# A change to a kernel

A Trainium2 kernel in Tile for eight cores. Each change is traced through the code before it is run; then its result is given, and at the end why.

## The inputs

From the reference program:

~~~python
D_MODEL = 2048
BATCH = 1
SEQ = 1024
DEPTH = 1
MIX_WIDTH = D_MODEL
DA_HEADS = 8
DA_HEAD_DIM = 64
DA_WIDTH = DA_HEADS * 2 * DA_HEAD_DIM
GDN_HEADS = 8
GDN_HEAD_DIM = 128
GDN_WIDTH = GDN_HEADS * GDN_HEAD_DIM
CONV_K = 4
GDN_CHUNK = 64
Q_BLOCK = 128
REL_BUCKETS = 32
REL_MAX_DIST = 128
RMS_EPS = 1e-6
NEG_INF = -1e30
IN_COLS = 4 * DA_WIDTH + 4 * GDN_WIDTH + 2 * GDN_HEADS
kernel_name = "hymba_diffattn_gdn_hybrid"
_drawn_inputs = setup_float32
def setup_float32(seed: int = 0) -> dict:
    key = jax.random.key(0)
    ks = jax.random.split(key, 16)
    f32 = jnp.float32
    x = jax.random.normal(ks[0], (BATCH, SEQ, D_MODEL), f32)
    norm_w = 1.0 + 0.02 * jax.random.normal(ks[1], (DEPTH, D_MODEL), f32)
    w_in = jax.random.normal(ks[2], (DEPTH, D_MODEL, IN_COLS), f32) * (D_MODEL ** -0.5)
    w_out = jax.random.normal(ks[3], (DEPTH, MIX_WIDTH, D_MODEL), f32) * (MIX_WIDTH ** -0.5)
    lambda_q1 = 0.1 * jax.random.normal(ks[4], (DEPTH, DA_HEAD_DIM), f32)
    lambda_k1 = 0.1 * jax.random.normal(ks[5], (DEPTH, DA_HEAD_DIM), f32)
    lambda_q2 = 0.1 * jax.random.normal(ks[6], (DEPTH, DA_HEAD_DIM), f32)
    lambda_k2 = 0.1 * jax.random.normal(ks[7], (DEPTH, DA_HEAD_DIM), f32)
    da_subln_w = 1.0 + 0.02 * jax.random.normal(ks[8], (DEPTH, 2 * DA_HEAD_DIM), f32)
    rel_bias = 0.5 * jax.random.normal(ks[9], (REL_BUCKETS, DA_HEADS), f32)
    conv_w = jax.random.normal(ks[10], (DEPTH, CONV_K, 3 * GDN_WIDTH), f32) * (CONV_K ** -0.5)
    a_log = jnp.log(jax.random.uniform(ks[11], (DEPTH, GDN_HEADS), f32, 1.0, 16.0))
    dt_bias = 0.1 * jax.random.normal(ks[12], (DEPTH, GDN_HEADS), f32)
    gdn_norm_w = 1.0 + 0.02 * jax.random.normal(ks[13], (DEPTH, GDN_HEAD_DIM), f32)
    final_norm_w = 1.0 + 0.02 * jax.random.normal(ks[14], (D_MODEL,), f32)
    return {"x": x, "norm_w": norm_w, "w_in": w_in, "w_out": w_out,
            "lambda_q1": lambda_q1, "lambda_k1": lambda_k1, "lambda_q2": lambda_q2, "lambda_k2": lambda_k2,
            "da_subln_w": da_subln_w, "rel_bias": rel_bias, "conv_w": conv_w, "a_log": a_log,
            "dt_bias": dt_bias, "gdn_norm_w": gdn_norm_w, "final_norm_w": final_norm_w}
def setup_float32(seed=0):
    import zlib
    import numpy as np
    out = dict(_drawn_inputs(seed))
    spreads = {}
    factors = {'norm_w': 3.085,
     'lambda_k1': 5.876,
     'lambda_q2': 6.25,
     'da_subln_w': 8.0,
     'dt_bias': 8.0,
     'gdn_norm_w': 8.0,
     'final_norm_w': 2.785}
    for name, (base, spread) in spreads.items():
        noise = np.random.default_rng([zlib.crc32(name.encode()), seed]).standard_normal(out[name].shape)
        drawn = base * np.exp(spread * noise) if base else spread * noise
        out[name] = __import__('jax').numpy.asarray(drawn.astype(out[name].dtype))
    for name, factor in factors.items():
        out[name] = (out[name] * factor).astype(out[name].dtype)
    return out
def setup_inputs():
    return {k: jnp.asarray(v).astype(jnp.bfloat16) for k, v in setup_float32(0).items()}
~~~

## The kernel

This version passes the check below. Parts that the changes do not touch are left out, as marked.

~~~python
import math
import numpy as np
import ml_dtypes
# ... lines 4 to 10 stand in the diff
ACT = mybir.ActivationFunctionType
AX = mybir.AxisListType
T = 1024
D = 2048
KT = 16
NB = 8
EPS = 1e-6
# ... lines 18 to 24 stand in the diff
        "w_out": (None, None, CORES),
        "rel_bias": (None, CORES),
        "a_log": (None, CORES),
        "dt_bias": (None, CORES),
        "final_norm_w": (CORES,),
    }
def _bucket(n):
    n = np.maximum(n, 0)
    large = 16 + (np.log(np.maximum(n, 16).astype(np.float32) / np.float32(16)) / np.float32(math.log(128 / 16)) * np.float32(16)).astype(np.int32)
    large = np.minimum(large, 31)
    return np.where(n < 16, n, large)
def _consts():
    p = np.arange(128)
    ident = np.eye(128, dtype=np.float32)
# ... lines 39 to 53 left out
def kernel(tc, ins, outs):
# ... lines 55 to 57 left out
    w_out = ins["w_out"][0, :, :]
# ... lines 59 to 61 left out
    cb_d = nc.inline_tensor(cb_np, name="cb_const")
    oh_d = nc.inline_tensor(oh_np, name="oh_const")
    rb_d = nc.dram_tensor("rb_scratch", [1, 1152], BF)
    pid = nc.partition_id()
    import contextlib
    es = contextlib.ExitStack()
    with es:
        const = es.enter_context(tc.sbuf_pool(name="const", bufs=1))
        big = es.enter_context(tc.sbuf_pool(name="big", bufs=1))
        wk = es.enter_context(tc.sbuf_pool(name="wk", bufs=2))
        pst = es.enter_context(tc.psum_pool(name="pst", bufs=2))
        ees = contextlib.ExitStack()
        early = ees.enter_context(tc.sbuf_pool(name="early", bufs=1))
        wv = w_in.rearrange("(k p) c -> p k c", p=128)
        xv = x.rearrange("(b p) d -> p b d", p=128)
        wg = early.tile([128, KT, 384], BF, name="wg")
# ... lines 78 to 112 stand in the diff
        nc.scalar.dma_start(out=vrow[29:30, :], in_=ins["gdn_norm_w"][:, :])
        nc.scalar.dma_start(out=cf[:], in_=cf_d[:, :])
        lamv = const.tile([128, 4, 64], BF, name="lamv")
        for i, n in enumerate(("lambda_q1", "lambda_k1", "lambda_q2", "lambda_k2")):
            nc.scalar.dma_start(out=lamv[:, i, :], in_=ins[n][0:1, :].to_broadcast([128, 64]))
        ad = const.tile([128, 2], BF, name="ad")
        nc.scalar.dma_start(out=ad[:, 0:1], in_=ins["a_log"][:, :].to_broadcast([128, 1]))
        nc.scalar.dma_start(out=ad[:, 1:2], in_=ins["dt_bias"][:, :].to_broadcast([128, 1]))
        fw = const.tile([128, 256], BF, name="fw")
        nc.scalar.dma_start(out=fw[:], in_=ins["final_norm_w"][:].unsqueeze(0).to_broadcast([128, 256]))
        rbt = const.tile([33, 1], BF, name="rbt")
        nc.vector.memset(rbt[:], MASKED)
# ... lines 125 to 174 stand in the diff
            nc.vector.tensor_tensor_reduce(lj[:], lamv[:, 2 * i, :], lamv[:, 2 * i + 1, :], 1.0, 0.0, ALU.mult, ALU.add, lam[:, i:i + 1])
        nc.scalar.activation(lam[:, 0:2], lam[:, 0:2], ACT.Exp)
        nc.vector.tensor_tensor(lam[:, 2:3], lam[:, 1:2], lam[:, 0:1], ALU.subtract)
        nc.vector.tensor_scalar(lam[:, 2:3], lam[:, 2:3], -LAMBDA_INIT, None, ALU.add)
        rbrow = const.tile([1, 1152], BF, name="rbrow")
        for c in range(3):
            rps = pst.tile([1, 384], F32, name="rps", tag="t")
            nc.tensor.matmul(rps[:], lhsT=rbt[:], rhs=oht[:, c * 384:(c + 1) * 384], start=True, stop=True)
            nc.scalar.copy(rbrow[:, c * 384:(c + 1) * 384], rps[:])
        nc.sync.dma_start(out=rb_d[:, :], in_=rbrow[:])
        biast = big.tile([128, T], BF, name="biast")
        src = rb_d[:, :]
        biasr = early.tile([128, T], BF, name="biasr")
        nc.sync.dma_start(out=biasr[:], in_=bass.AP(src.tensor, 0, [[1, 128], [1, T]]))
        for h in range(2):
# ... lines 190 to 204 stand in the diff
        beta = const.tile([128, NB], F32, name="beta")
        sp = const.tile([128, 4, NB], F32, name="sp")
        gdec = const.tile([128, NB], F32, name="gdec")
        nc.scalar.activation(ea[:], ad[:, 0:1], ACT.Exp)
        nc.scalar.activation(beta[:], ab[:, :, 0], ACT.Exp, scale=-1.0)
        nc.vector.tensor_scalar(beta[:], beta[:], 1.0, None, ALU.add)
        nc.vector.reciprocal(beta[:], beta[:])
        nc.vector.tensor_scalar(sp[:, 0, :], ab[:, :, 1], dtb[:], None, ALU.add)
        nc.vector.tensor_scalar(sp[:, 1, :], sp[:, 0, :], 0.0, None, ALU.max)
        nc.scalar.activation(sp[:, 2, :], sp[:, 0, :], ACT.Abs)
        nc.scalar.activation(sp[:, 2, :], sp[:, 2, :], ACT.Exp, scale=-1.0)
        nc.scalar.activation(sp[:, 3, :], sp[:, 2, :], ACT.Ln, bias=1.0)
        nc.vector.tensor_tensor(gdec[:], sp[:, 1, :], sp[:, 3, :], ALU.add)
# ... lines 218 to 251 stand in the diff
                nc.tensor.matmul(gr_ps[:, c, :], lhsT=onesf, rhs=gu[:], start=True, stop=True)
            nc.vector.tensor_copy(glast[:, h * 4:h * 4 + 4], gr_ps[:, :, 127])
            md = early.tile([128, 4, 128], F32, name="md")
            nc.vector.tensor_tensor(md[:], causal.unsqueeze(1).to_broadcast([128, 4, 128]), gr_ps[:], ALU.subtract)
            nc.scalar.activation(eG[:, h * 4:h * 4 + 4, :], gr_ps[:], ACT.Exp)
            for c in range(4):
                nc.scalar.activation(Dm[:, h * 4 + c, :], md[:, c, :], ACT.Exp, bias=gcol[:, h * 4 + c:h * 4 + c + 1])
        expg = const.tile([128, NB], F32, name="expg")
        egl = const.tile([128, NB], F32, name="egl")
        kdf = const.tile([128, NB], F32, name="kdf")
        bge = const.tile([128, NB], F32, name="bge")
        nc.scalar.activation(expg[:], gcol[:], ACT.Exp)
        nc.scalar.activation(egl[:], glast[:], ACT.Exp)
# ... lines 265 to 270 stand in the diff
        for nm, i, sc in (("k", 1, rqk[:, 1, :]), ("q", 0, rqk[:, 0, :]), ("v", 2, beta[:])):
            tp = pst.tile([128, NB, 128], BF, name="tpk", tag="t")
            for c in range(NB):
                nc.tensor.transpose(tp[:, c, :], qkvs[i][:, c * 128:(c + 1) * 128], ident)
            o = big.tile([128, NB, 128], BF, name=f"tok_{nm}")
            nc.vector.tensor_tensor(o[:], tp[:], bcn(sc), ALU.mult)
            tok[nm] = o
        kh, qh, vb = tok["k"], tok["q"], tok["v"]
        hT = {}
        for nm in ("k", "q"):
            tp = pst.tile([128, NB, 128], BF, name="tph", tag="t")
            for c in range(NB):
                nc.tensor.transpose(tp[:, c, :], tok[nm][:, c, :], ident)
            o = big.tile([128, NB, 128], BF, name=f"hT_{nm}")
            nc.scalar.copy(o[:], tp[:])
# ... lines 286 to 299 stand in the diff
            def gp(dt=F32):
# ... lines 301 to 308 stand in the diff
                    nc.tensor.matmul(ps[:, c, :], lhsT=lhs[:, c, :], rhs=rhs[:, c, :], start=True, stop=True)
                return ps
            def tr4(a):
                ps = gp(BF)
                for c in range(4):
                    nc.tensor.transpose(ps[:, c, :], a[:, c, :], ident)
                return ps
            def ev(nm, ps, eng):
                o = st(nm)
                if eng == "a":
                    nc.scalar.copy(o[:], ps[:])
                else:
                    nc.vector.tensor_copy(o[:], ps[:])
                return o
            def evadd(nm, ps, a):
                o = st(nm)
                nc.vector.tensor_tensor(o[:], ps[:], a[:], ALU.add)
# ... lines 326 to 332 stand in the diff
            for i, c in enumerate(cs):
                nc.tensor.matmul(kk[:, i, :], lhsT=khT[:, c, :], rhs=khT[:, c, :], start=True, stop=True)
            N = st("N")
            for i, c in enumerate(cs):
                nc.vector.scalar_tensor_tensor(N[:, i, :], kk[:, i, :], nbeta[:, c:c + 1], Dm[:, c, :], ALU.mult, ALU.mult)
            for i, c in enumerate(cs):
                nc.tensor.matmul(qk[:, i, :], lhsT=qhT[:, c, :], rhs=khT[:, c, :], start=True, stop=True)
            qkm = st("qkm")
            nc.vector.tensor_tensor(qkm[:], qk[:], Dm[:, g * 4:g * 4 + 4, :], ALU.mult)
            qkt_ps = tr4(qkm)
            nc.scalar.copy(qkT[:, g * 4:g * 4 + 4, :], qkt_ps[:])
            NT = ev("NT", tr4(N), "a")
            N0, N0T = mask("N0", N, masks[0]), mask("N0T", NT, masksT[0])
            NlT = [None] + [mask(f"N{l}T", NT, masksT[l]) for l in (1, 2, 3)]
            idb = ident.unsqueeze(1).to_broadcast([128, 4, 128])
            Y = st("Y0")
            nc.vector.tensor_tensor(Y[:], N0T[:], idb, ALU.add)
            P, PT = N0, N0T
            for lv in range(3):
# ... lines 352 to 356 left out
                Y = evadd("Y", mm4(P, Y), Y)
            X = ev("X", tr4(Y), "a")
            for l in (1, 2, 3):
                C = ev("C", mm4(NlT[l], X), "a")
                if l < 3:
                    Xn = evadd("Xn", mm4(Y, C), X)
                    Y = evadd("Y", mm4(C, Y), Y)
                    X = Xn
                else:
                    ps = mm4(C, Y)
                    nc.vector.tensor_tensor(YT[:, g * 4:g * 4 + 4, :], ps[:], Y[:], ALU.add)
            ps = gp()
            for i, c in enumerate(cs):
                nc.tensor.matmul(ps[:, i, :], lhsT=kbg[:, c, :], rhs=YT[:, c, :], start=True, stop=True)
            nc.scalar.mul(nwT[:, g * 4:g * 4 + 4, :], ps[:], -1.0)
        qT = big.tile([128, T], BF, name="qT")
        kTt = big.tile([128, T], BF, name="kTt")
        for s, dst in ((0, qT), (1, kTt)):
# ... lines 375 to 392 stand in the diff
            nc.scalar.activation(th[:], ps[:, 128:384], ACT.Tanh, scale=hr[:, b:b + 1])
            gzt = big.tile([128, 256], BF, name=f"gz{b}")
# ... lines 395 to 410 stand in the diff
            nc.gpsimd.tensor_scalar(s1[:, 0:1], s1[:, 0:1], 1.0 / 128, EPS, ALU.mult, ALU.add)
            nc.gpsimd.tensor_tensor(s1[:, 1:2], s1[:, 0:1], neghalf[:, 0:1], ALU.pow)
            nc.gpsimd.tensor_tensor(s1[:, 1:2], s1[:, 1:2], hr[:, b:b + 1], ALU.mult)
            og = wk.tile([128, 128], BF, name="og")
# ... lines 415 to 514 stand in the diff
~~~

## The check

Each version is built for the chip and then run in the instruction-level simulator with its race detector on. The run must end, and the outputs must be finite and agree with the reference within bounds. A version can fail by a data race, a semaphore race, a deadlock, NaN or inf, wrong values, a read of memory that it has not written, or a refusal by the build. The simulator fills memory that was never written with NaN and refuses most reads of bytes that still belong to an earlier tile. Tile gives a tile its slot at its first write; tiles of one tag take their slots in the order in which the code first writes them, while other ready work may be reordered; a deadlock over slots is found when the kernel is built. The race detector takes semaphore waits and drains, with what follows from them, as order. Queue order serves between TensorE's matmuls and transposes, except in the row-tile case below; on another engine it does not order a compute instruction's write after an earlier compute instruction's read, whatever the distance. It also counts as data races, when nothing orders them, two engines on one PSUM bank and 32-partition quadrant, reads included; two matmuls from different row tiles of one tiling mode into one bank and quadrant; and two Pool instructions in which different Q7 cores both read or both write the same 16 partitions, the cores being counted from each operand's start partition. A wait on an engine's compute instruction covers its earlier compute instructions. Most reads of SBUF or PSUM bytes last written under another tensor's name are refused, padding included.

## Change 1, to the kernel above

~~~diff
--- before.py
+++ after.py
@@ -4,7 +4,6 @@
 import concourse.bass as bass
 import concourse.tile as tile
 from concourse import mybir
-from concourse.kernels.custom_comms.mesh import tile_mesh_allgather_device
 BF = mybir.dt.bfloat16
 F32 = mybir.dt.float32
 ALU = mybir.AluOpType
@@ -18,7 +17,9 @@
 LAMBDA_INIT = 0.8 - 0.6 * math.exp(-0.3 * 0)
 CORES = ("core_a", "core_b", "hbm")
 GROUPS = [list(range(8))]
-NPIECE = 4
+KL = 4
+NXP = (16 - KL) // 4
+PIECES = [(0, 1), (2, 3), (4, 5), (6,), (7,)]
 MASKED = -1e30
 def input_shard_spec():
     return {
@@ -78,35 +79,45 @@
         wqk = early.tile([128, KT, 256], BF, name="wqk")
         wx = big.tile([128, KT, 384], BF, name="wx")
         wab = early.tile([128, KT, 16], BF, name="wab")
-        xT = [big.tile([128, T], BF, name=f"xT{k}") for k in range(KT)]
-        def wsec(dst, col, sec, k0, k1):
-            nc.sync.dma_start(out=dst[:, k0:k1, col * 128:(col + 1) * 128], in_=wv[:, k0:k1, bass.ds(pid * 128 + sec * 1024, 128)])
+        xT = [big.tile([128, T], BF, name=f"xT{k}") for k in range(KL)]
+        xg = [big.tile([128, 8, 4, 128], BF, name=f"xg{j}") for j in range(NXP)]
+        xo = early.tile([128, D], BF, name="xo")
+        xTo = early.tile([128, KT, 128], BF, name="xTo")
+        def xrhs(kt, h):
+            if kt < KL:
+                return xT[kt][:, h * 512:(h + 1) * 512].rearrange("p (a b) -> p a b", a=4)
+            return xg[(kt - KL) // 4][:, h * 4:(h + 1) * 4, (kt - KL) % 4, :]
+        def xblk(kt, b):
+            if kt < KL:
+                return xT[kt][:, b * 128:(b + 1) * 128]
+            return xg[(kt - KL) // 4][:, b, (kt - KL) % 4, :]
+        def wsec(dst, col, sec, k0, k1, eng=None):
+            (eng or nc.sync).dma_start(out=dst[:, k0:k1, col * 128:(col + 1) * 128], in_=wv[:, k0:k1, bass.ds(pid * 128 + sec * 1024, 128)])
         cb = const.tile([128, 11 * 128], BF, name="cb")
         ident = cb[:, 0:128]
         onesb = cb[:, 128:256]
         masks = [cb[:, 256 + i * 128:384 + i * 128] for i in range(4)]
+        masksT = [cb[:, 768 + i * 128:896 + i * 128] for i in range(4)]
         flip = cb[:, 1280:1408]
-        masksT = [cb[:, 768 + i * 128:896 + i * 128] for i in range(4)]
         cf = const.tile([128, 512], F32, name="cf")
         identf, upperf, onesf, causal = (cf[:, i * 128:(i + 1) * 128] for i in range(4))
-        nc.scalar.dma_start(out=cb[:], in_=cb_d[:, :])
+        nc.sync.dma_start(out=xo[:], in_=x[bass.ds(pid * 128, 128), :])
+        nc.scalar.dma_start(out=cb[:, 0:128], in_=cb_d[:, 0:128])
         vrow = const.tile([32, 128], BF, name="vrow")
         nc.vector.memset(vrow[:], 0.0)
         nc.scalar.dma_start(out=vrow[0:16, :], in_=ins["norm_w"][0, :].rearrange("(k p) -> k p", p=128))
         xps = []
-        for kp in range(8):
-            xp = early.tile([128, NB, 256], BF, name="xp", bufs=4)
+        for kp in range(KL // 2):
+            xp = early.tile([128, NB, 256], BF, name="xp", bufs=KL // 2)
             nc.sync.dma_start(out=xp[:], in_=xv[:, :, kp * 256:(kp + 1) * 256])
             xps.append(xp)
-            if kp % 2 == 0:
-                for s in range(3):
-                    wsec(wg, s, 4 + s, kp * 2, kp * 2 + 4)
-        nc.sync.dma_start(out=wab[:], in_=wv[:, :, 8192:8208])
-        for s in range(2):
-            wsec(wqk, s, s, 0, KT)
-        wsec(wx, 0, 2, 0, KT)
-        wsec(wx, 1, 3, 0, KT)
-        wsec(wx, 2, 7, 0, KT)
+            for s in range(3):
+                wsec(wg, s, 4 + s, kp * 2, kp * 2 + 2)
+        nc.scalar.dma_start(out=cb[:, 128:], in_=cb_d[:, 128:])
+        nc.scalar.dma_start(out=wab[:], in_=wv[:, :, 8192:8208])
+        for k0 in range(KL, KT, 4):
+            for s in range(3):
+                wsec(wg, s, 4 + s, k0, k0 + 4)
         for s in range(3):
             nc.scalar.dma_start(out=vrow[16 + 4 * s:20 + 4 * s, :], in_=ins["conv_w"][0, :, bass.ds(pid * 128 + s * 1024, 128)])
         nc.scalar.dma_start(out=vrow[28:29, :], in_=ins["da_subln_w"][:, :])
@@ -125,50 +136,79 @@
         nc.scalar.dma_start(out=rbt[0:32, :], in_=ins["rel_bias"][:, :])
         oht = early.tile([33, 1152], BF, name="oht")
         nc.scalar.dma_start(out=oht[:], in_=oh_d[:, :])
+        for s in range(2):
+            wsec(wqk, s, s, 0, KT)
+        wsec(wx, 0, 2, 0, KT)
+        wsec(wx, 1, 3, 0, KT)
+        wsec(wx, 2, 7, 0, KT)
         neghalf = const.tile([128, 16], F32, name="neghalf")
         nc.gpsimd.memset(neghalf[:], -0.5)
-        vt_ps = pst.tile([128, 32], BF, name="vt_ps", tag="t")
-        nc.tensor.transpose(vt_ps[:], vrow[:], ident[0:32, 0:32])
         vt = const.tile([128, 32], F32, name="vt")
-        nc.vector.tensor_copy(vt[:], vt_ps[:])
-        nc.vector.tensor_scalar(vt[:, 28:29], vt[:, 28:29], 1.0 - LAMBDA_INIT, None, ALU.mult)
-        ss = const.tile([128, NB, 8], F32, name="ss")
-        sqj = wk.tile([128, 256], BF, name="sqj")
-        qkv_pre = []
-        with tc.psum_pool(name="psA", bufs=1) as psA:
+        vt_ps = pst.tile([128, 16], BF, name="vt_ps", tag="t")
+        nc.tensor.transpose(vt_ps[:], vrow[0:16, :], ident[0:16, 0:16])
+        nc.vector.tensor_copy(vt[:, 0:16], vt_ps[:])
+        sqo = early.tile([128, D], BF, name="sqo")
+        rown = const.tile([128, 4], F32, name="rown")
+        nc.scalar.activation(sqo[:], xo[:], ACT.Square, accum_out=rown[:, 0:1])
+        nc.vector.tensor_scalar(rown[:, 1:2], rown[:, 0:1], 1.0 / D, EPS, ALU.mult, ALU.add)
+        nc.gpsimd.tensor_tensor(rown[:, 2:3], rown[:, 1:2], neghalf[:, 0:1], ALU.pow)
+        arecv = const.tile([128, 8, 6], BF, name="arecv")
+        asend = const.tile([128, 8, 6], BF, name="asend")
+        with tc.collective(replica_groups=GROUPS, shared_outs=[t[:] for t in xg] + [arecv[:]], sems=NXP + 1) as cc:
+            for j in list(range(NXP)) + [-1]:
+                k0 = KL + 4 * j
+                tp = pst.tile([128, 4, 128], BF, name="tpo", tag="t")
+                for k in range(4):
+                    nc.tensor.transpose(tp[:, k, :], xo[:, (k0 + k) * 128:(k0 + k + 1) * 128], ident)
+                nc.vector.tensor_tensor(xTo[:, k0:k0 + 4, :], tp[:], vt[:, k0:k0 + 4].unsqueeze(2).to_broadcast([128, 4, 128]), ALU.mult)
+                if j >= 0:
+                    inc = cc.remote_dma_broadcast_einops(xg[j][:], xTo[:, k0:k0 + 4, :], remote_sem=cc.sems[j], repeat="R p k t -> S p R k t")
+                    cc.wait_inc(cc.sems[j], inc, acquire=[xg[j][:]])
+            qkv_pre = []
+            psA_cm = tc.psum_pool(name="psA", bufs=1)
+            psA = psA_cm.__enter__()
             acc = [[psA.tile([128, 512], F32, name=f"acc{s}{h}") for h in range(2)] for s in range(3)]
-            for kt in range(KT):
+            def p1(kt):
+                for s in range(3):
+                    for h in range(2):
+                        nc.tensor.matmul(acc[s][h][:].rearrange("p (a b) -> p a b", a=4), lhsT=wg[:, kt, s * 128:(s + 1) * 128], rhs=xrhs(kt, h), start=kt == 0, stop=kt == KT - 1)
+            for kt in range(KL):
                 xp = xps[kt // 2]
-                if kt % 2 == 0:
-                    for b in range(NB):
-                        nc.scalar.activation(sqj[:], xp[:, b, :], ACT.Square, accum_out=ss[:, b, kt // 2:kt // 2 + 1])
                 tp = pst.tile([128, T], BF, name="tp", tag="t")
                 for b in range(NB):
                     nc.tensor.transpose(tp[:, b * 128:(b + 1) * 128], xp[:, b, (kt % 2) * 128:(kt % 2 + 1) * 128], ident)
                 nc.vector.tensor_scalar(xT[kt][:], tp[:], vt[:, kt:kt + 1], None, ALU.mult)
-                for s in range(3):
-                    for h in range(2):
-                        nc.tensor.matmul(acc[s][h][:], lhsT=wg[:, kt, s * 128:(s + 1) * 128], rhs=xT[kt][:, h * 512:(h + 1) * 512], start=kt == 0, stop=kt == KT - 1)
-            ssum = const.tile([128, NB], F32, name="ssum")
-            nc.vector.tensor_reduce(ssum[:], ss[:], axis=AX.X, op=ALU.add)
-            nc.vector.tensor_scalar(ssum[:], ssum[:], 1.0 / D, EPS, ALU.mult, ALU.add)
-            rstd = const.tile([128, NB], F32, name="rstd")
-            nc.gpsimd.tensor_tensor(rstd[:], ssum[:], neghalf[:, 0:NB], ALU.pow)
-            rstd_bc = early.tile([128, T], F32, name="rstd_bc")
-            for h in range(2):
-                rb_ps = pst.tile([128, 512], F32, name="rb_ps", tag="t")
-                for c in range(4):
-                    dg = wk.tile([128, 128], F32, name="dg")
-                    nc.vector.tensor_scalar(dg[:], identf, rstd[:, h * 4 + c:h * 4 + c + 1], None, ALU.mult)
-                    nc.tensor.matmul(rb_ps[:, c * 128:(c + 1) * 128], lhsT=onesf, rhs=dg[:], start=True, stop=True)
-                nc.scalar.copy(rstd_bc[:, h * 512:(h + 1) * 512], rb_ps[:])
-            for s in range(3):
-                pre = early.tile([128, T + 3], BF, name=f"pre{s}")
-                nc.gpsimd.memset(pre[:, 0:3], 0.0)
-                for h in range(2):
-                    nc.vector.tensor_tensor(pre[:, 3 + h * 512:3 + (h + 1) * 512], acc[s][h][:], rstd_bc[:, h * 512:(h + 1) * 512], ALU.mult)
-                qkv_pre.append(pre)
-        psB = es.enter_context(tc.psum_pool(name="psB", bufs=2))
+                p1(kt)
+            p1(KL)
+            abo_ps = pst.tile([128, 16], F32, name="abo_ps", tag="t")
+            for kt in range(KT):
+                nc.tensor.matmul(abo_ps[:], lhsT=xTo[:, kt, :], rhs=wab[:, kt, :], start=kt == 0, stop=kt == KT - 1)
+            abo = const.tile([128, 8, 3], F32, name="abo")
+            nc.vector.tensor_scalar(abo[:, :, 0:2], abo_ps[:].rearrange("p (j h) -> p h j", j=2), rown[:, 2:3], None, ALU.mult)
+            nc.vector.tensor_copy(abo[:, :, 2:3], rown[:, 2:3].unsqueeze(1).to_broadcast([128, 8, 1]))
+            nc.vector.tensor_copy(asend[:, :, 0:3], abo[:])
+            nc.vector.tensor_tensor(asend[:, :, 3:6], abo[:], asend[:, :, 0:3], ALU.subtract)
+            inc = cc.remote_dma_broadcast_einops(arecv[:], asend[:], remote_sem=cc.sems[NXP], rearrange="R p S f -> S p R f")
+            cc.wait_inc(cc.sems[NXP], inc, acquire=[arecv[:]])
+        for kt in range(KL + 1, KT):
+            p1(kt)
+        abr = const.tile([128, NB, 3], F32, name="abr")
+        nc.vector.tensor_tensor(abr[:], arecv[:, :, 0:3], arecv[:, :, 3:6], ALU.add)
+        ab = abr[:, :, 0:2]
+        rstd = const.tile([128, NB], F32, name="rstd")
+        nc.vector.tensor_copy(rstd[:], abr[:, :, 2])
+        vt_ps2 = pst.tile([128, 32], BF, name="vt_ps2", tag="t")
+        nc.tensor.transpose(vt_ps2[:], vrow[:], ident[0:32, 0:32])
+        nc.vector.tensor_copy(vt[:, 16:32], vt_ps2[:, 16:32])
+        nc.vector.tensor_scalar(vt[:, 28:29], vt[:, 28:29], 1.0 - LAMBDA_INIT, None, ALU.mult)
+        rstd_bc = early.tile([128, T], F32, name="rstd_bc")
+        for h in range(2):
+            rb_ps = pst.tile([128, 512], F32, name="rb_ps", tag="t")
+            for c in range(4):
+                dg = wk.tile([128, 128], F32, name="dg")
+                nc.vector.tensor_scalar(dg[:], identf, rstd[:, h * 4 + c:h * 4 + c + 1], None, ALU.mult)
+                nc.tensor.matmul(rb_ps[:, c * 128:(c + 1) * 128], lhsT=onesf, rhs=dg[:], start=True, stop=True)
+            nc.scalar.copy(rstd_bc[:, h * 512:(h + 1) * 512], rb_ps[:])
         lam = const.tile([128, 4], F32, name="lam")
         lj = const.tile([128, 64], F32, name="lj")
         for i in range(2):
@@ -190,15 +230,6 @@
             fps = pst.tile([128, 512], F32, name="fps", tag="t")
             nc.tensor.matmul(fps[:], lhsT=flip, rhs=biasr[:, h * 512:(h + 1) * 512], start=True, stop=True)
             nc.scalar.copy(biast[:, h * 512:(h + 1) * 512], fps[:])
-        ab_ps = psB.tile([128, NB, 2], F32, name="ab_ps", tag="gd")
-        wab_l = early.tile([128, KT, 2], BF, name="wab_l")
-        wabv = wab[:].rearrange("p k (j h) -> p k j h", h=8)
-        nc.gpsimd.tensor_copy(wab_l[:], wabv[:, :, :, bass.ds(pid, 1)].squeeze(3))
-        for b in range(NB):
-            for kt in range(KT):
-                nc.tensor.matmul(ab_ps[:, b, :], lhsT=xT[kt][:, b * 128:(b + 1) * 128], rhs=wab_l[:, kt, :], start=kt == 0, stop=kt == KT - 1)
-        ab = const.tile([128, NB, 2], F32, name="ab")
-        nc.vector.tensor_tensor(ab[:], ab_ps[:], rstd[:].unsqueeze(2).to_broadcast([128, NB, 2]), ALU.mult)
         ea = const.tile([128, 1], F32, name="ea")
         dtb = const.tile([128, 1], F32, name="dtb")
         nc.vector.tensor_copy(dtb[:], ad[:, 1:2])
@@ -218,34 +249,15 @@
         nc.vector.tensor_scalar(gdec[:], gdec[:], ea[:], -1.0, ALU.mult, ALU.mult)
         nbeta = const.tile([128, NB], F32, name="nbeta")
         nc.vector.tensor_scalar(nbeta[:], beta[:], -1.0, None, ALU.mult)
-        qkvs = []
-        for s in range(3):
-            y = early.tile([128, T], F32, name="convy")
-            pre = qkv_pre[s]
-            nc.vector.tensor_scalar(y[:], pre[:, 0:T], vt[:, 16 + 4 * s:17 + 4 * s], None, ALU.mult)
-            for j in range(1, 4):
-                nc.vector.scalar_tensor_tensor(y[:], pre[:, j:j + T], vt[:, 16 + 4 * s + j:17 + 4 * s + j], y[:], ALU.mult, ALU.add)
-            o = early.tile([128, T], BF, name=f"silu{s}")
-            nc.scalar.activation(o[:], y[:], ACT.Silu)
-            qkvs.append(o)
-        st_ps = psB.tile([128, 3, NB], F32, name="st_ps", tag="gd")
-        for i in range(2):
-            sq = early.tile([128, T], BF, name="sqqk")
-            nc.gpsimd.tensor_tensor(sq[:], qkvs[i][:], qkvs[i][:], ALU.mult)
-            for c in range(NB):
-                nc.tensor.matmul(st_ps[:, i, c:c + 1], lhsT=sq[:, c * 128:(c + 1) * 128], rhs=onesb[:, 0:1], start=True, stop=True)
-        nc.tensor.matmul(st_ps[:, 2, :], lhsT=upperf, rhs=gdec[:], start=True, stop=True)
-        rqk = const.tile([128, 2, NB], F32, name="rqk")
+        gc_ps = pst.tile([128, NB], F32, name="gc_ps", tag="t")
+        nc.tensor.matmul(gc_ps[:], lhsT=upperf, rhs=gdec[:], start=True, stop=True)
         gcol = const.tile([128, NB], F32, name="gcol")
-        nc.vector.tensor_scalar(rqk[:], st_ps[:, 0:2, :], EPS, None, ALU.add)
-        nc.vector.tensor_copy(gcol[:], st_ps[:, 2, :])
-        nc.gpsimd.tensor_tensor(rqk[:], rqk[:], neghalf[:].rearrange("p (a b) -> p a b", a=2), ALU.pow)
-        nc.vector.tensor_scalar(rqk[:, 0, :], rqk[:, 0, :], 128.0 ** -0.5, None, ALU.mult)
+        nc.vector.tensor_copy(gcol[:], gc_ps[:])
         Dm = big.tile([128, NB, 128], BF, name="Dm")
         eG = big.tile([128, NB, 128], BF, name="eG")
         glast = const.tile([128, NB], F32, name="glast")
         for h in range(2):
-            gr_ps = psB.tile([128, 4, 128], F32, name="gr_ps", tag="gd")
+            gr_ps = pst.tile([128, 4, 128], F32, name="gr_ps", tag="t")
             for c in range(4):
                 gu = wk.tile([128, 128], F32, name="gu")
                 nc.gpsimd.tensor_scalar(gu[:], upperf, gdec[:, h * 4 + c:h * 4 + c + 1], None, ALU.mult)
@@ -265,6 +277,34 @@
         nc.vector.tensor_tensor(kdf[:], glast[:], gcol[:], ALU.subtract)
         nc.scalar.activation(kdf[:], kdf[:], ACT.Exp)
         nc.vector.tensor_tensor(bge[:], beta[:], expg[:], ALU.mult)
+        for s in range(3):
+            pre = early.tile([128, T + 3], BF, name=f"pre{s}")
+            nc.gpsimd.memset(pre[:, 0:3], 0.0)
+            for h in range(2):
+                nc.vector.tensor_tensor(pre[:, 3 + h * 512:3 + (h + 1) * 512], acc[s][h][:], rstd_bc[:, h * 512:(h + 1) * 512], ALU.mult)
+            qkv_pre.append(pre)
+        psA_cm.__exit__(None, None, None)
+        psB = es.enter_context(tc.psum_pool(name="psB", bufs=2, reuse_waits="tile"))
+        qkvs = []
+        for s in range(3):
+            y = early.tile([128, T], F32, name="convy")
+            pre = qkv_pre[s]
+            nc.vector.tensor_scalar(y[:], pre[:, 0:T], vt[:, 16 + 4 * s:17 + 4 * s], None, ALU.mult)
+            for j in range(1, 4):
+                nc.vector.scalar_tensor_tensor(y[:], pre[:, j:j + T], vt[:, 16 + 4 * s + j:17 + 4 * s + j], y[:], ALU.mult, ALU.add)
+            o = early.tile([128, T], BF, name=f"silu{s}")
+            nc.scalar.activation(o[:], y[:], ACT.Silu)
+            qkvs.append(o)
+        st_ps = psB.tile([128, 2, NB], F32, name="st_ps", tag="gd")
+        for i in range(2):
+            sq = early.tile([128, T], BF, name="sqqk")
+            nc.gpsimd.tensor_tensor(sq[:], qkvs[i][:], qkvs[i][:], ALU.mult)
+            for c in range(NB):
+                nc.tensor.matmul(st_ps[:, i, c:c + 1], lhsT=sq[:, c * 128:(c + 1) * 128], rhs=onesb[:, 0:1], start=True, stop=True)
+        rqk = const.tile([128, 2, NB], F32, name="rqk")
+        nc.vector.tensor_scalar(rqk[:], st_ps[:], EPS, None, ALU.add)
+        nc.gpsimd.tensor_tensor(rqk[:], rqk[:], neghalf[:].rearrange("p (a b) -> p a b", a=2), ALU.pow)
+        nc.vector.tensor_scalar(rqk[:, 0, :], rqk[:, 0, :], 128.0 ** -0.5, None, ALU.mult)
         def bcn(col):
             return col.unsqueeze(2).to_broadcast([128, NB, 128])
         tok = {}
@@ -286,14 +326,14 @@
             hT[nm] = o
         khT, qhT = hT["k"], hT["q"]
         kbg = big.tile([128, NB, 128], BF, name="kbg")
-        kdec = big.tile([128, NB, 128], BF, name="kdec")
-        qgT = big.tile([128, NB, 128], BF, name="qgT")
+        kdec = kh
+        qgT = eG
         for c in range(NB):
             nc.gpsimd.tensor_scalar(kbg[:, c, :], kh[:, c, :], bge[:, c:c + 1], None, ALU.mult)
             nc.gpsimd.tensor_scalar(kdec[:, c, :], kh[:, c, :], kdf[:, c:c + 1], None, ALU.mult)
         nc.gpsimd.tensor_tensor(qgT[:], qhT[:], eG[:], ALU.mult)
-        YT = big.tile([128, NB, 128], BF, name="YT")
-        nwT = big.tile([128, NB, 128], BF, name="nwT")
+        YT = big.tile([128, NB, 128], BF, name="YT", tag="tok_q")
+        nwT = big.tile([128, NB, 128], BF, name="nwT", tag="hT_k")
         qkT = big.tile([128, NB, 128], BF, name="qkT")
         for g in range(2):
             cs = list(range(g * 4, g * 4 + 4))
@@ -301,8 +341,8 @@
                 return psB.tile([128, 4, 128], dt, name="gp", tag="gd")
             def st(nm):
                 if nm in ("N1T", "N2T", "N3T"):
-                    return wk.tile([128, 4, 128], BF, name=nm)
-                return wk.tile([128, 4, 128], BF, name="st", bufs=12)
+                    return early.tile([128, 4, 128], BF, name=nm, bufs=2)
+                return early.tile([128, 4, 128], BF, name="st", bufs=12)
             def mm4(lhs, rhs, dt=F32):
                 ps = gp(dt)
                 for c in range(4):
@@ -326,7 +366,7 @@
                 return o
             def mask(nm, a, m):
                 o = st(nm)
-                nc.vector.tensor_tensor(o[:], a[:], m.unsqueeze(1).to_broadcast([128, 4, 128]), ALU.mult)
+                nc.gpsimd.tensor_tensor(o[:], a[:], m.unsqueeze(1).to_broadcast([128, 4, 128]), ALU.mult)
                 return o
             kk = gp()
             qk = gp()
@@ -375,18 +415,26 @@
             for h in range(2):
                 ps = psB.tile([128, 512], F32, name="pqk", tag="pj")
                 for kt in range(KT):
-                    nc.tensor.matmul(ps[:], lhsT=wqk[:, kt, s * 128:(s + 1) * 128], rhs=xT[kt][:, h * 512:(h + 1) * 512], start=kt == 0, stop=kt == KT - 1)
+                    nc.tensor.matmul(ps[:].rearrange("p (a b) -> p a b", a=4), lhsT=wqk[:, kt, s * 128:(s + 1) * 128], rhs=xrhs(kt, h), start=kt == 0, stop=kt == KT - 1)
                 if s == 0:
                     nc.vector.scalar_tensor_tensor(dst[:, h * 512:(h + 1) * 512], ps[:], 0.125, rstd_bc[:, h * 512:(h + 1) * 512], ALU.mult, ALU.mult)
                 else:
                     nc.vector.tensor_tensor(dst[:, h * 512:(h + 1) * 512], ps[:], rstd_bc[:, h * 512:(h + 1) * 512], ALU.mult)
+        ees.close()
+        late = es.enter_context(tc.sbuf_pool(name="late", bufs=2, reuse_waits="tile"))
+        wo = late.tile([128, KT, 256], BF, name="wo", bufs=1)
+        xres = late.tile([128, NB, 256], BF, name="xres", bufs=1)
+        nc.sync.dma_start(out=wo[:], in_=w_out.rearrange("(k p) c -> p k c", p=128))
+        nc.sync.dma_start(out=xres[:], in_=xv[:, :, bass.ds(pid * 256, 256)])
+        gath = [late.tile([128, 8, len(p) * 256], BF, name=f"gath{i}", bufs=1) for i, p in enumerate(PIECES)]
+        yall = [late.tile([128, 8, len(p) * 258], BF, name=f"yall{i}", bufs=1) for i, p in enumerate(PIECES)]
         hr = const.tile([128, NB], F32, name="hr")
         nc.vector.tensor_scalar(hr[:], rstd[:], 0.5, None, ALU.mult)
         vda, gz = [], []
-        for b in range(NB):
+        def project(b):
             ps = psB.tile([128, 384], F32, name="pvz", tag="pj")
             for kt in range(KT):
-                nc.tensor.matmul(ps[:], lhsT=xT[kt][:, b * 128:(b + 1) * 128], rhs=wx[:, kt, :], start=kt == 0, stop=kt == KT - 1)
+                nc.tensor.matmul(ps[:], lhsT=xblk(kt, b), rhs=wx[:, kt, :], start=kt == 0, stop=kt == KT - 1)
             v = big.tile([128, 128], BF, name=f"vda{b}")
             nc.scalar.activation(v[:], ps[:, 0:128], ACT.Copy, scale=rstd[:, b:b + 1])
             th = wk.tile([128, 256], F32, name="th")
@@ -395,16 +443,7 @@
             nc.vector.scalar_tensor_tensor(gzt[:], th[:], 1.0, ps[:, 128:384], ALU.add, ALU.mult)
             vda.append(v)
             gz.append(gzt)
-        ees.close()
-        late = es.enter_context(tc.sbuf_pool(name="late", bufs=2))
-        wo = late.tile([128, KT, 256], BF, name="wo", bufs=1)
-        xres = late.tile([128, NB, 256], BF, name="xres", bufs=1)
-        nc.scalar.dma_start(out=xres[:], in_=xv[:, :, bass.ds(pid * 256, 256)])
-        nc.scalar.dma_start(out=wo[:], in_=w_out.rearrange("(k p) c -> p k c", p=128))
-        PB = NB // NPIECE
-        SW = PB * 256 + 2 * PB
-        mine = [None] * NPIECE
-        def epilogue(o_ps, b, col, which):
+        def epilogue(o_ps, b, col, which, dst):
             jk = wk.tile([128, 128], BF, name="jk")
             s1 = wk.tile([128, 2], F32, name="eps_s")
             nc.scalar.activation(jk[:], o_ps[:], ACT.Square, accum_out=s1[:, 0:1])
@@ -415,100 +454,121 @@
             nc.vector.scalar_tensor_tensor(og[:], o_ps[:], s1[:, 1:2], gz[b][:, which * 128:(which + 1) * 128], ALU.mult, ALU.mult)
             tp = pst.tile([128, 128], BF, name="otp", tag="t")
             nc.tensor.transpose(tp[:], og[:], ident)
-            nc.vector.tensor_scalar(mine[b // PB][:, which, (b % PB) * 128:(b % PB + 1) * 128], tp[:], vt[:, col:col + 1], None, ALU.mult)
-        S = wk.tile([128, 128], F32, name="S")
-        Sb = None
-        yh = [None] * NB
-        if True:
+            nc.scalar.activation(dst, tp[:], ACT.Copy, scale=vt[:, col:col + 1])
+        state = {}
+        def gdn(b, dst):
+            S, Sb = state.get("S"), state.get("Sb")
+            vn_ps = psB.tile([128, 128], F32, name="vn_ps", tag="gd")
+            nc.tensor.matmul(vn_ps[:], lhsT=YT[:, b, :], rhs=vb[:, b, :], start=True, stop=b == 0)
+            if b:
+                nc.tensor.matmul(vn_ps[:], lhsT=nwT[:, b, :], rhs=Sb[:], start=False, stop=True)
+            vn = wk.tile([128, 128], BF, name="vn")
+            nc.vector.tensor_copy(vn[:], vn_ps[:])
+            if b < NB - 1:
+                kv = psB.tile([128, 128], F32, name="kv", tag="gd")
+                nc.tensor.matmul(kv[:], lhsT=kdec[:, b, :], rhs=vn[:], start=True, stop=True)
+                Sbn = wk.tile([128, 128], BF, name="Sb")
+                Sn = wk.tile([128, 128], F32, name="S")
+                if b:
+                    nc.vector.scalar_tensor_tensor(Sbn[:], S[:], egl[:, b:b + 1], kv[:], ALU.mult, ALU.add)
+                    nc.vector.scalar_tensor_tensor(Sn[:], S[:], egl[:, b:b + 1], kv[:], ALU.mult, ALU.add)
+                else:
+                    nc.vector.tensor_copy(Sbn[:], kv[:])
+                    nc.vector.tensor_copy(Sn[:], kv[:])
+                state["S"], state["Sb"] = Sn, Sbn
+            og_ps = psB.tile([128, 128], F32, name="og_ps", tag="gd")
+            if b:
+                nc.tensor.matmul(og_ps[:], lhsT=qgT[:, b, :], rhs=Sb[:], start=True, stop=False)
+            nc.tensor.matmul(og_ps[:], lhsT=qkT[:, b, :], rhs=vn[:], start=b == 0, stop=True)
+            epilogue(og_ps, b, 29, 1, dst)
+        def attend(b, dst):
+            n = (b + 1) * 128
+            ps_p, dgs = [], []
+            for m in range(2):
+                sb = wk.tile([128, T], F32, name="sb")
+                mx = wk.tile([128, 4], F32, name="mx")
+                pieces = [(c0, min(c0 + 512, n)) for c0 in range(0, n, 512)]
+                for pi, (c0, c1) in enumerate(pieces):
+                    sps = psB.tile([128, 512], F32, name="sps", tag="sc")
+                    nc.tensor.matmul(sps[:, 0:c1 - c0], lhsT=qT[m * 64:(m + 1) * 64, b * 128:(b + 1) * 128], rhs=kTt[m * 64:(m + 1) * 64, c0:c1], start=True, stop=True)
+                    off = T - n
+                    nc.vector.tensor_tensor_reduce(sb[:, c0:c1], sps[:, 0:c1 - c0], biast[:, off + c0:off + c1], -1.0, 3e38 if pi == 0 else mx[:, 0:1], ALU.add, ALU.min, mx[:, pi:pi + 1])
+                pt = wk.tile([128, T], BF, name=f"pt{m}")
+                last = len(pieces) - 1
+                nc.scalar.activation(pt[:, 0:n], sb[:, 0:n], ACT.Exp, scale=-1.0, bias=mx[:, last:last + 1], accum_out=mx[:, 2:3])
+                nc.vector.reciprocal(mx[:, 3:4], mx[:, 2:3])
+                dgb = wk.tile([128, 128], BF, name=f"dgb{m}")
+                if m == 0:
+                    nc.vector.tensor_scalar(dgb[:], ident, mx[:, 3:4], None, ALU.mult)
+                else:
+                    nc.vector.tensor_scalar(dgb[:], ident, mx[:, 3:4], lam[:, 2:3], ALU.mult, ALU.mult)
+                ps_p.append(pt)
+                dgs.append(dgb)
+            at = wk.tile([128, T], BF, name="at")
+            for c0 in range(0, b + 1, 4):
+                c1 = min(c0 + 4, b + 1)
+                aps = pst.tile([128, 512], F32, name="aps", tag="t")
+                for c in range(c0, c1):
+                    for m in range(2):
+                        nc.tensor.matmul(aps[:, (c - c0) * 128:(c - c0 + 1) * 128], lhsT=ps_p[m][:, c * 128:(c + 1) * 128], rhs=dgs[m][:], start=m == 0, stop=m == 1)
+                nc.scalar.copy(at[:, c0 * 128:c1 * 128], aps[:, 0:(c1 - c0) * 128])
+            o_ps = psB.tile([128, 128], F32, name="o_ps", tag="sc")
+            for c in range(b + 1):
+                nc.tensor.matmul(o_ps[:], lhsT=at[:, c * 128:(c + 1) * 128], rhs=vda[c][:], start=c == 0, stop=c == b)
+            epilogue(o_ps, b, 28, 0, dst)
+        with tc.collective(replica_groups=GROUPS, shared_outs=[t[:] for t in gath + yall], sems=2 * len(PIECES)) as cc:
+            nsem = [0]
+            def send(dst, src, pat):
+                sem = cc.sems[nsem[0]]
+                nsem[0] += 1
+                inc = cc.remote_dma_broadcast_einops(dst, src, remote_sem=sem, repeat=pat)
+                cc.wait_inc(sem, inc, acquire=[dst])
+            def outproj(i):
+                blocks = PIECES[i]
+                ysend = late.tile([128, 2 * 258], BF, name="ysend")
+                n = len(blocks)
+                yf = late.tile([128, 2], F32, name="yf")
+                for bb, blk in enumerate(blocks):
+                    ops = psB.tile([128, 256], F32, name="ops", tag="pj")
+                    nc.tensor.matmul(ops[:], lhsT=ident, rhs=xres[:, blk, :], start=True, stop=False)
+                    for r_ in range(8):
+                        nc.tensor.matmul(ops[:], lhsT=gath[i][:, r_, (2 * bb + 1) * 128:(2 * bb + 2) * 128], rhs=wo[:, 8 + r_, :], start=False, stop=False)
+                    for r_ in range(8):
+                        nc.tensor.matmul(ops[:], lhsT=gath[i][:, r_, 2 * bb * 128:(2 * bb + 1) * 128], rhs=wo[:, r_, :], start=False, stop=r_ == 7)
+                    yj = wk.tile([128, 256], BF, name="yj")
+                    nc.scalar.activation(yj[:], ops[:], ACT.Square, accum_out=yf[:, bb:bb + 1])
+                    nc.vector.tensor_tensor(ysend[:, bb * 256:(bb + 1) * 256], ops[:], fw[:], ALU.mult)
+                yl = ysend[:, n * 256:]
+                nc.vector.tensor_copy(yl[:, 0:n], yf[:, 0:n])
+                nc.vector.tensor_tensor(yl[:, n:2 * n], yf[:, 0:n], yl[:, 0:n], ALU.subtract)
+                send(yall[i][:], ysend[:, 0:n * 258], "R p f -> S p R f")
+            def finish(i):
+                blocks = PIECES[i]
+                n = len(blocks)
+                fs = wk.tile([128, 2, 2], F32, name="fs")
+                for bb in range(n):
+                    nc.vector.tensor_reduce(fs[:, 0, bb:bb + 1], yall[i][:, :, n * 256 + bb::n], axis=AX.XY, op=ALU.add)
+                nc.vector.tensor_scalar(fs[:, 0, 0:n], fs[:, 0, 0:n], 1.0 / D, EPS, ALU.mult, ALU.add)
+                nc.gpsimd.tensor_tensor(fs[:, 1, 0:n], fs[:, 0, 0:n], neghalf[:, 0:n], ALU.pow)
+                for bb, blk in enumerate(blocks):
+                    ot = yall[i][:, :, bb * 256:(bb + 1) * 256]
+                    nc.vector.tensor_scalar(ot, ot, fs[:, 1, bb:bb + 1], None, ALU.mult)
+                    nc.sync.dma_start(out=out[blk * 128:(blk + 1) * 128, :].rearrange("p (r c) -> p r c", r=8), in_=ot)
             for b in range(NB):
-                if b % PB == 0:
-                    mine[b // PB] = late.tile([128, 2, PB * 128], BF, name="mine")
-                vn_ps = psB.tile([128, 128], F32, name="vn_ps", tag="gd")
-                nc.tensor.matmul(vn_ps[:], lhsT=YT[:, b, :], rhs=vb[:, b, :], start=True, stop=b == 0)
-                if b:
-                    nc.tensor.matmul(vn_ps[:], lhsT=nwT[:, b, :], rhs=Sb[:], start=False, stop=True)
-                vn = wk.tile([128, 128], BF, name="vn")
-                nc.vector.tensor_copy(vn[:], vn_ps[:])
-                if b < NB - 1:
-                    kv = psB.tile([128, 128], F32, name="kv", tag="gd")
-                    nc.tensor.matmul(kv[:], lhsT=kdec[:, b, :], rhs=vn[:], start=True, stop=True)
-                    Sbn = wk.tile([128, 128], BF, name="Sb")
-                    Sn = wk.tile([128, 128], F32, name="S")
-                    if b:
-                        nc.vector.scalar_tensor_tensor(Sbn[:], S[:], egl[:, b:b + 1], kv[:], ALU.mult, ALU.add)
-                        nc.vector.scalar_tensor_tensor(Sn[:], S[:], egl[:, b:b + 1], kv[:], ALU.mult, ALU.add)
-                    else:
-                        nc.vector.tensor_copy(Sbn[:], kv[:])
-                        nc.vector.tensor_copy(Sn[:], kv[:])
-                og_ps = psB.tile([128, 128], F32, name="og_ps", tag="gd")
-                if b:
-                    nc.tensor.matmul(og_ps[:], lhsT=qgT[:, b, :], rhs=Sb[:], start=True, stop=False)
-                nc.tensor.matmul(og_ps[:], lhsT=qkT[:, b, :], rhs=vn[:], start=b == 0, stop=True)
-                epilogue(og_ps, b, 29, 1)
-                if b < NB - 1:
-                    S, Sb = Sn, Sbn
-                n = (b + 1) * 128
-                ps_p, dgs = [], []
-                for m in range(2):
-                    sb = wk.tile([128, T], F32, name="sb")
-                    mx = wk.tile([128, 4], F32, name="mx")
-                    pieces = [(c0, min(c0 + 512, n)) for c0 in range(0, n, 512)]
-                    for pi, (c0, c1) in enumerate(pieces):
-                        sps = psB.tile([128, 512], F32, name="sps", tag="sc")
-                        nc.tensor.matmul(sps[:, 0:c1 - c0], lhsT=qT[m * 64:(m + 1) * 64, b * 128:(b + 1) * 128], rhs=kTt[m * 64:(m + 1) * 64, c0:c1], start=True, stop=True)
-                        off = T - n
-                        nc.vector.tensor_tensor_reduce(sb[:, c0:c1], sps[:, 0:c1 - c0], biast[:, off + c0:off + c1], -1.0, 3e38 if pi == 0 else mx[:, 0:1], ALU.add, ALU.min, mx[:, pi:pi + 1])
-                    pt = wk.tile([128, T], BF, name=f"pt{m}")
-                    last = len(pieces) - 1
-                    nc.scalar.activation(pt[:, 0:n], sb[:, 0:n], ACT.Exp, scale=-1.0, bias=mx[:, last:last + 1], accum_out=mx[:, 2:3])
-                    nc.vector.reciprocal(mx[:, 3:4], mx[:, 2:3])
-                    dgb = wk.tile([128, 128], BF, name=f"dgb{m}")
-                    if m == 0:
-                        nc.vector.tensor_scalar(dgb[:], ident, mx[:, 3:4], None, ALU.mult)
-                    else:
-                        nc.vector.tensor_scalar(dgb[:], ident, mx[:, 3:4], lam[:, 2:3], ALU.mult, ALU.mult)
-                    ps_p.append(pt)
-                    dgs.append(dgb)
-                at = wk.tile([128, T], BF, name="at")
-                for c0 in range(0, b + 1, 4):
-                    c1 = min(c0 + 4, b + 1)
-                    aps = pst.tile([128, 512], F32, name="aps", tag="t")
-                    for c in range(c0, c1):
-                        for m in range(2):
-                            nc.tensor.matmul(aps[:, (c - c0) * 128:(c - c0 + 1) * 128], lhsT=ps_p[m][:, c * 128:(c + 1) * 128], rhs=dgs[m][:], start=m == 0, stop=m == 1)
-                    nc.scalar.copy(at[:, c0 * 128:c1 * 128], aps[:, 0:(c1 - c0) * 128])
-                o_ps = psB.tile([128, 128], F32, name="o_ps", tag="sc")
-                for c in range(b + 1):
-                    nc.tensor.matmul(o_ps[:], lhsT=at[:, c * 128:(c + 1) * 128], rhs=vda[c][:], start=c == 0, stop=c == b)
-                epilogue(o_ps, b, 28, 0)
-                if b % PB == PB - 1:
-                    i = b // PB
-                    gath = late.tile([128, 8, 2, PB * 128], BF, name="gath")
-                    ysend = late.tile([128, SW], BF, name="ysend")
-                    yall = late.tile([128, 8, SW], BF, name="yall")
-                    tile_mesh_allgather_device(tc, gath[:], mine[i][:], "R p a f -> S p R a f", replica_groups=GROUPS)
-                    yf = late.tile([128, PB], F32, name="yf")
-                    yl = ysend[:, PB * 256:]
-                    for bb in range(PB):
-                        blk = i * PB + bb
-                        ops = psB.tile([128, 256], F32, name="ops", tag="pj")
-                        for kt in range(KT):
-                            nc.tensor.matmul(ops[:], lhsT=gath[:, kt % 8, kt // 8, bb * 128:(bb + 1) * 128], rhs=wo[:, kt, :], start=kt == 0, stop=kt == KT - 1)
-                        y = wk.tile([128, 256], F32, name="y")
-                        nc.vector.tensor_tensor(y[:], ops[:], xres[:, blk, :], ALU.add)
-                        yj = wk.tile([128, 256], BF, name="yj")
-                        nc.scalar.activation(yj[:], y[:], ACT.Square, accum_out=yf[:, bb:bb + 1])
-                        nc.vector.tensor_tensor(ysend[:, bb * 256:(bb + 1) * 256], y[:], fw[:], ALU.mult)
-                    nc.vector.tensor_copy(yl[:, 0:PB], yf[:])
-                    nc.vector.tensor_tensor(yl[:, PB:2 * PB], yf[:], yl[:, 0:PB], ALU.subtract)
-                    tile_mesh_allgather_device(tc, yall[:], ysend[:], "R p f -> S p R f", replica_groups=GROUPS)
-                    for bb in range(PB):
-                        blk = i * PB + bb
-                        fs = wk.tile([128, 2], F32, name="fs")
-                        fsum = yall[:, :, PB * 256 + bb::PB]
-                        nc.vector.tensor_reduce(fs[:, 0:1], fsum, axis=AX.XY, op=ALU.add)
-                        nc.vector.tensor_scalar(fs[:, 0:1], fs[:, 0:1], 1.0 / D, EPS, ALU.mult, ALU.add)
-                        nc.gpsimd.tensor_tensor(fs[:, 1:2], fs[:, 0:1], neghalf[:, 0:1], ALU.pow)
-                        ot = yall[:, :, bb * 256:(bb + 1) * 256]
-                        nc.vector.tensor_scalar(ot, ot, fs[:, 1:2], None, ALU.mult)
-                        nc.sync.dma_start(out=out[blk * 128:(blk + 1) * 128, :].rearrange("p (r c) -> p r c", r=8), in_=ot)
+                i = next(i for i, p in enumerate(PIECES) if b in p)
+                if b == PIECES[i][0]:
+                    mine = late.tile([128, 512], BF, name="mine")
+                off = PIECES[i].index(b) * 256
+                project(b)
+                gdn(b, mine[:, off + 128:off + 256])
+                attend(b, mine[:, off:off + 128])
+                if b == PIECES[i][-1]:
+                    send(gath[i][:], mine[:, 0:len(PIECES[i]) * 256], "R p f -> S p R f")
+                    if i:
+                        outproj(i - 1)
+                    if i > 1:
+                        finish(i - 2)
+            n = len(PIECES)
+            outproj(n - 1)
+            finish(n - 2)
+            finish(n - 1)
~~~

### Trace

1. The diff, hunk by hunk.
 - Imports and constants: `KL = 4`, so NXP = 3, and five PIECES replace NPIECE.
 - Load hunk: xT shrinks to 4 tiles. New are xg (3 x [128,8,4,128]), xo, xTo, `xrhs`, `xblk`; DMAs are reordered and `cb` is loaded in two parts.
 - Front hunk: the rstd of each core's own rows of x computed, a collective with 4 semaphores, xg and arecv received, psA entered by hand.
 - The a/b hunk: `ab_ps` and `wab_l` go; `ab` is a slice of `abr`.
 - Decay and conv hunk: `gc_ps` and `gr_ps` move to pst tag "t"; conv moves later; psA closes before psB opens.
 - Aliases: `kdec = kh`, `qgT = eG`, YT on tag "tok_q", nwT on tag "hT_k".
 - `st` tiles move to early; `mask` moves to gpsimd.
 - Projection: early closes sooner, late opens, `project(b)` enters the loop.
 - Tail: functions for gdn, attend, outproj and finish, under one collective with 10 semaphores.

2. Weight loads. For kp = 0 and 1, `wsec(wg, s, 4 + s, kp * 2, kp * 2 + 2)` fills k 0:2 and 2:4; the later loop fills 4:8, 8:12, 12:16. All 16 are covered. xp has two slots for two tiles. `cb[:, 0:128]` and `cb[:, 128:]` together cover all 1408 columns.

3. Are vrow and vt read before they are written? The first transpose reads `vrow[0:16, :]`, rows covered by the memset and the norm_w DMA, and writes vt[:, 0:16]. vt_ps2 later reads all 32 rows after the other DMAs and copies columns 16:32. Uses of vt 16 and up (conv, 28, 29) come after. Both transposes have even counts. Closed.

4. Exchange of x. Trips j = 0, 1, 2, -1 give k0 = 4, 8, 12, 0, so xTo is complete. xTo[:, k0:k0+4, :] goes to slot R of every core's xg[j]. Receiver: xg[j][:, b, k, :] is block b because `xo` takes rows pid*128. `xrhs(4, 0)` reads xg[0][:, 0:4, 0, :] and `xrhs(15, 1)` reads xg[2][:, 4:8, 3, :], both [128,4,128], matching the rearranged 512-column accumulator. Each xg has its own semaphore, waited with `acquire=[xg[j][:]]`, so no increment can satisfy another's wait. Every send precedes any local consumer of remote data, so no ring between cores forms.

5. The a/b exchange. `abo_ps` accumulates 16 k-tiles of xTo (norm weight included) against wab; "p (j h) -> p h j" puts head h's two values in abo[:, h, 0:2], and rown[:, 2:3] multiplies by the row's rstd. asend holds a bf16 high part in 0:3 and a remainder in 3:6; "R p S f -> S p R f" sends head S to core S, stored by source R, which is the block. abr sums the two parts in fp32. Column 2 is rstd by block, so `rstd` is right for all 8 blocks. This replaces a selection by pid with the same indices.

6. PSUM. During the accumulation, pst has 2 banks and psA 6: eight. After `psA_cm.__exit__`, psB has tags gd, pj, sc with two each: six. The accumulators are read into pre before the exit. gr_ps is 4*128*4 = 2048 bytes, one bank. p1 runs kt 0 to 3, 4, then 5 to 15, with start at 0 and stop at 15.

7. `kdec = kh`. For each c, kbg reads kh[:, c] and then kdec overwrites the same columns from themselves. The k transposes into hT_k come earlier in the code, so the tracked write-after-read orders them. For qgT = eG, the Pool instruction reads and writes the same elements; no other read of the original eG follows. Every later `kh` reader wants kdec. Closed.

8. Does nwT on tag "hT_k" deadlock? The first write is `nc.scalar.mul(nwT[:, g * 4:g * 4 + 4, :], ps[:], -1.0)` in g = 0, but khT is still read in g = 1 by the kk and qk matmuls. The mul must therefore follow those. Its ps holds one gd bank, say A. Bank B comes free when YT has been added from the preceding ps. Then kk of g = 1 takes B, N reads it on VectorE, B is released, and qk takes B. The qk matmuls are khT's last readers. None of these needs nwT, a ScalarE result of g = 1, or bank A, and 12 st slots leave room for N. hT_k is then released, the mul runs, and A returns. Tag order on gd is ps, kk, qk, kept. Reordering of ready work carries kk past the mul. The question closes without a cycle.

9. YT on "tok_q": tok_q's last readers are the q transposes into hT_q, before the g loop. khT and qhT are separate tags. Closed.

10. `mask` on gpsimd: its inputs are N (an st tile) and NT (evacuated by `ev`), both SBUF, with constant masks. The Trainium skill's PSUM page bars GpSimd only from PSUM; no PSUM operand appears.

11. Space, since the pools shift. Big: wx 12288, xT 8192, xg 24576, fifteen further 2048-byte units, 75776 bytes in all. Early: about 88.9 KB, with wg 12288, st 12288, wqk 8192 and xp 8192 the largest. wk is near 29.7 KB and const near 10 KB. The sum is about 204 KB of the roughly 213 KB the SBUF page leaves. Late, about 82 KB, replaces early. It fits.

12. Early tiles after `ees.close()`: project reads wx, xT and xg (big) and rstd (const); gdn reads big tiles; rstd_bc and wqk have their last uses before it. Late reuses those bytes; its tiles wait on the earlier owners.

13. Tail. b = 0, 1 fill mine at off 0 and 256, attention first and gdn second; b = 6 and 7 fill 256 columns each. outproj uses gath[(2bb+1)*128] with wo[8+r] and gath[2bb*128] with wo[r]: the old order. The residual enters as ident times xres in the starting matmul, exact in fp32. Sends: five gath and five yall, ten semaphores, each used once. finish with n = 2 reads columns 512+bb step 2, two values; n = 1 reads 256 and 257. Both match yl. outproj calls are i = 0 to 3 in the loop, 4 after; finish calls 0 to 2, then 3 and 4. All eight blocks are stored.

14. gdn state: at b the new Sb takes the other slot while og_ps(b) reads the old; at b+1 the first slot is free again. S behaves likewise. project(b) precedes epilogue(b), so gz[b] and vda[0..b] exist. ops holds a pj bank while waiting for gath, but each core's send of that piece does not depend on those ops.

15. Weighing. No certain fault was met. The riskiest access is nwT's first write over hT_k, closed by the g = 1 qk matmuls needing only bank B. The residual risk is in how the collective handles receive tiles placed over early's bytes, which the printed lines leave to its entry and `acquire`. The forecast is a pass.

Verdict before the run: it passes the check (chance of passing: 75 in 100).

### Result

The version passed the check.

## Why change 1 passed

A near version read memory that it had not written, or went out of bounds:

~~~text
concourse.bass_interp.WorkerFailure: Worker process crashed during simulation: 1 (exit code 1), 2 (exit code 1), 3 (exit code 1), 4 (exit code 1), 5 (exit code 1), 6 (exit code 1), 8 (exit code 1)
Worker 1 raised RuntimeError: Attempt to read data for sbuf tensor gathg1_1092 (id: 152) accessed memory that's potentially conflicting with
- wab_119 (line 81, id: 9)
(The other workers' errors are in this exception's `raised`, and on stderr.)
~~~

From that version to this one (the hunks that bear on the fault; one other is left out):

~~~diff
--- before.py
+++ after.py
@@ -427,6 +427,5 @@
         nc.sync.dma_start(out=wo[:], in_=w_out.rearrange("(k p) c -> p k c", p=128))
         nc.sync.dma_start(out=xres[:], in_=xv[:, :, bass.ds(pid * 256, 256)])
-        gathg = [late.tile([128, 8, 512], BF, name=f"gathg{i}", bufs=1) for i in range(2)]
-        gathd = [late.tile([128, 8, len(p) * 128], BF, name=f"gathd{i}", bufs=1) for i, p in enumerate(PIECES)]
+        gath = [late.tile([128, 8, len(p) * 256], BF, name=f"gath{i}", bufs=1) for i, p in enumerate(PIECES)]
         yall = [late.tile([128, 8, len(p) * 258], BF, name=f"yall{i}", bufs=1) for i, p in enumerate(PIECES)]
         hr = const.tile([128, NB], F32, name="hr")
@@ -534,7 +533,7 @@
                     nc.tensor.matmul(ops[:], lhsT=ident, rhs=xres[:, blk, :], start=True, stop=False)
                     for r_ in range(8):
-                        nc.tensor.matmul(ops[:], lhsT=gathg[blk // 4][:, r_, (blk % 4) * 128:(blk % 4 + 1) * 128], rhs=wo[:, 8 + r_, :], start=False, stop=False)
+                        nc.tensor.matmul(ops[:], lhsT=gath[i][:, r_, (2 * bb + 1) * 128:(2 * bb + 2) * 128], rhs=wo[:, 8 + r_, :], start=False, stop=False)
                     for r_ in range(8):
-                        nc.tensor.matmul(ops[:], lhsT=gathd[i][:, r_, bb * 128:(bb + 1) * 128], rhs=wo[:, r_, :], start=False, stop=r_ == 7)
+                        nc.tensor.matmul(ops[:], lhsT=gath[i][:, r_, 2 * bb * 128:(2 * bb + 1) * 128], rhs=wo[:, r_, :], start=False, stop=r_ == 7)
                     yj = wk.tile([128, 256], BF, name="yj")
                     nc.scalar.activation(yj[:], ops[:], ACT.Square, accum_out=yf[:, bb:bb + 1])
@@ -557,17 +556,13 @@
                     nc.sync.dma_start(out=out[blk * 128:(blk + 1) * 128, :].rearrange("p (r c) -> p r c", r=8), in_=ot)
             for b in range(NB):
-                project(b)
-                if b % 4 == 0:
-                    mg = late.tile([128, 512], BF, name="mineg")
-                gdn(b, mg[:, (b % 4) * 128:(b % 4 + 1) * 128])
-                if b % 4 == 3:
-                    send(gathg[b // 4][:], mg[:], "R p f -> S p R f")
                 i = next(i for i, p in enumerate(PIECES) if b in p)
                 if b == PIECES[i][0]:
-                    md_ = late.tile([128, 256], BF, name="mined")
-                off = PIECES[i].index(b) * 128
-                attend(b, md_[:, off:off + 128])
+                    mine = late.tile([128, 512], BF, name="mine")
+                off = PIECES[i].index(b) * 256
+                project(b)
+                gdn(b, mine[:, off + 128:off + 256])
+                attend(b, mine[:, off:off + 128])
                 if b == PIECES[i][-1]:
-                    send(gathd[i][:], md_[:, 0:len(PIECES[i]) * 128], "R p f -> S p R f")
+                    send(gath[i][:], mine[:, 0:len(PIECES[i]) * 256], "R p f -> S p R f")
                     if i:
                         outproj(i - 1)
~~~

The place that could most easily break is the tail's `outproj`, which must read received tiles only after the code has announced them. A fact settled from the tools' source decides this: `cc.wait_inc(sem, inc, acquire=[dst])` executes nothing itself, and of this core's accesses of `dst` only the later ones wait.

Here `send(gath[i][:], ...)` stands at `b == PIECES[i][-1]`, and `outproj(i - 1)` comes only at the end of the next piece (for the last piece, after the loop). So the reads of `gath[i - 1]` come after its send: piece 2 (blocks 4 and 5) is sent at b = 5 and read at b = 6.

The near version gathered the recurrent half per four blocks. `send(gathg[b // 4][:], ...)` for `gathg[1]` stood at b = 7, while `outproj(2)`, still called at b = 6, read `gathg[blk // 4]` = `gathg[1]` for blocks 4 and 5. No announcement preceded that read, so it did not wait for the arrival of `gathg[1]`.

Its bytes still belonged to `wab` of the closed `early` pool, and the message names exactly `gathg1` against `wab`. The message names the tile but not the instruction; that the read was the one in `outproj(2)` follows by elimination, since the other readers of `gathg[1]`, `outproj(3)` and `outproj(4)`, stand after its send and wait for its count. Nothing about the chip is shown (not run).

The trace in hindsight. The forecast was right. Step 13 came nearest: it listed the `outproj` calls as 0 to 3 in the loop and 4 after, but did not set each read against its `send`. Step 14 spoke only of waiting for `gath`, and step 15 named `nwT` as the riskiest access.

Step 4's "Every send precedes any local consumer of remote data" holds for the three `xg` sends that the step treats, but not for the fourth send of the same collective. The `arecv` send stands after `p1(KL)`, which reads `xg[0]`; no ring forms, because the `xg` sends need no remote data. Step 13's "the old order" is true only of which rows of `wo` meet which half: the old loop summed `wo` 0 to 15 in turn, while the new one sums the `wo[:, 8 + r_, :]` products before the `wo[:, r_, :]` ones.

Step 8 assumed how slots are chosen, and step 15 left open receive tiles over `early`'s bytes; the pass settles both for this version: no deadlock over slots at the build, and the receive tiles in the simulator.

To carry over. When a gather is regrouped so that one received tile serves several pieces, list for each read the trip at which that tile's send and `wait_inc` stand in the code. A read traced before them does not wait for that arrival.
